# A change to a kernel

A Trainium2 kernel in Tile. Each change is traced through the code before it is run; then its result is given, and at the end why.

## The inputs

From the reference program:

~~~python
D_MODEL = 1024
BATCH = 1
SEQ = 256
DEPTH = 2
CHUNK = 64
Q_BLOCK = 128
P_DIM = 256
MLA_HEADS = 8
MLA_NOPE = 64
MLA_ROPE = 32
MLA_V = 64
Q_LORA = 256
KV_LORA = 256
ROPE_BASE = 10000.0
SB_HEADS = 8
SB_DIM = 64
FOX_HEADS = 16
FOX_DIM = 64
D_FF = ((-(-8 * D_MODEL // 3)) + 255) // 256 * 256
DEEPNORM_ALPHA = (2.0 * DEPTH) ** 0.25
DEEPNORM_BETA = (8.0 * DEPTH) ** -0.25
N_EVEN = (DEPTH + 1) // 2
N_ODD = DEPTH // 2
IN_A = Q_LORA + KV_LORA + MLA_ROPE
IN_B = 3 * SB_HEADS * SB_DIM
IN_C = 3 * FOX_HEADS * FOX_DIM + FOX_HEADS
MIX_A = MLA_HEADS * MLA_V + SB_HEADS * SB_DIM
MIX_C = FOX_HEADS * FOX_DIM
DEPTH_2 = 1
D_MIX = D_MODEL
RET_HEADS = 4
RET_DK = 128
RET_DV = 128
RET_CHUNK = 128
NSA_HEADS = 8
NSA_KV_GROUPS = 2
NSA_HPG = NSA_HEADS // NSA_KV_GROUPS
NSA_DH = 64
CMP_LEN = 32
CMP_STRIDE = 16
CMP_HID = 256
SEL_BLOCK = 64
SEL_TOPN = 16
WINDOW = 512
FORCED_SCORE = 1e9
ROPE_THETA = 10000.0
PEER_HEADS = 8
PEER_NKEYS = 128
PEER_TOPK = 16
PEER_DQ = 256
def setup_inputs(seed=0):
    out = dict(first_inputs(seed))
    for name, value in second_inputs(seed + 1).items():
        if name != "x":
            out[name + "_2"] = value
    return out
def setup_inputs(seed=0):
    import zlib
    import numpy as np
    out = dict(_drawn_inputs(seed))
    spreads = {}
    factors = {'a_q_norm': 8.0,
     'a_kv_norm': 8.0,
     'ple_b_gate': 8.0,
     'b_ada_2': 3.448,
     'g_norm_mix_2': 8.0,
     'pe_cmp_k_2': 8.0,
     'pe_cmp_v_2': 8.0,
     'w_cmp_k1_2': 3.569,
     'b_cmp_k1_2': 8.0,
     'w_cmp_k2_2': 3.546,
     'b_cmp_v1_2': 40.966,
     'g_norm_ffn_2': 7.647,
     'g_norm_final_2': 7.789}
    for name, (base, spread) in spreads.items():
        noise = np.random.default_rng([zlib.crc32(name.encode()), seed]).standard_normal(out[name].shape)
        drawn = base * np.exp(spread * noise) if base else spread * noise
        out[name] = __import__('jax').numpy.asarray(drawn.astype(out[name].dtype))
    for name, factor in factors.items():
        out[name] = (out[name] * factor).astype(out[name].dtype)
    return out
~~~

## The kernel

This version passes the check below. Parts that the changes do not touch are left out, as marked.

~~~python
import math
from contextlib import ExitStack
import numpy as np
import concourse.bass as bass
import concourse.tile as tile
from concourse import mybir
F32 = mybir.dt.float32
F32R = mybir.dt.float32r
BF = mybir.dt.bfloat16
U32 = mybir.dt.uint32
AF = mybir.ActivationFunctionType
ALU = mybir.AluOpType
# ... lines 13 to 17 left out
D = 1024
DFF = 2816
NF = DFF // 128
# ... lines 21 to 47 left out
def constants():
# ... lines 49 to 89 left out
    ab = np.zeros((32, 4))
# ... lines 91 to 99 left out
    cb = np.zeros((128, 4, 128))
# ... lines 101 to 105 left out
def feat(w, per):
    K, N = w.shape
    kc, nf = K // 128, N // 128
# ... lines 109 to 111 left out
def tokm(w, kper):
    K, N = w.shape
    return np.ascontiguousarray(
        w.reshape(K // 128 // kper, kper, 128, N).transpose(0, 2, 1, 3).reshape(K // 128 // kper, 128, kper * N))
def swap_half(a, axis=-1):
    x, y = np.split(a, 2, axis=axis)
    return np.concatenate([y, x], axis=axis)
def prep(z):
# ... lines 120 to 123 left out
    o["x_tm"] = np.ascontiguousarray(x.reshape(2, 128, D).transpose(1, 0, 2).reshape(128, 2 * D))
    o["x_T"] = np.ascontiguousarray(x.T.reshape(8, 128, 256).transpose(1, 0, 2).reshape(128, 2048))
    o["p_T"] = np.ascontiguousarray(z["p"][:, 0].transpose(0, 2, 1).reshape(2, 2, 128, 256)
                                    .transpose(0, 2, 1, 3).reshape(2, 128, 512))
    w = z["a_w_in"][0]
    cq, ckv, kr, sb = np.split(w, [256, 512, 544], axis=1)
    sb = sb.reshape(D, 3, 512)
    v = sb[:, 2]
    o["a_g0"] = tokm(np.concatenate([ckv, kr, v[:, :64]], 1), 4)
    o["a_g1"] = tokm(np.concatenate([cq, v[:, 64:160]], 1), 4)
    o["a_g2"] = tokm(v[:, 160:], 4)
    qk = np.stack([sb[:, 0].reshape(D, 4, 128), sb[:, 1].reshape(D, 4, 128)], 2).reshape(D, 1024)
    o["a_sb"] = feat(qk, 2)
    uq = z["a_w_uq"][0].reshape(256, 8, 96)
# ... lines 138 to 144 stand in the diff
    o["c_g0"] = tokm(np.concatenate([fl, v[:, :336]], 1), 4)
    o["c_g1"] = tokm(v[:, 336:688], 4)
    o["c_g2"] = tokm(v[:, 688:], 4)
    qk = np.stack([qkv[:, 0].reshape(D, 8, 128), qkv[:, 1].reshape(D, 8, 128)], 2).reshape(D, 2048)
    o["c_qk"] = feat(qk, 2)
    o["c_out"] = np.concatenate([tokm(z["c_w_out"][0][:, :512], 4), tokm(z["c_w_out"][0][:, 512:], 4)], 0)
    for l in range(2):
        w13 = np.stack([z["ffn_w1"][l].reshape(D, NF, 128), z["ffn_w3"][l].reshape(D, NF, 128)], 2).reshape(D, 2 * DFF)
        o[f"f13_{l}"] = feat(w13, 2)
        w2 = z["ffn_w2"][l]
        ch = np.zeros((2, 6, 128, 2048), np.float32)
        for h in range(2):
            k = 0
            for i, n in enumerate(W2C):
                ch[h, i, :, :n * 512] = tokm(w2[k * 128:(k + n) * 128, h * 512:(h + 1) * 512], n)[0]
                k += n
        o[f"f2_{l}"] = ch.reshape(12, 128, 2048)
        g = z["ple_w_gate"][l]
        o[f"pg_{l}"] = np.concatenate([tokm(g[:, :512], 4), tokm(g[:, 512:], 4)], 0)
        pp = z["ple_w_proj"][l]
        o[f"pp_{l}"] = tokm(pp, 2)
    o["ada"] = np.ascontiguousarray(z["w_ada_2"][0].reshape(4, 2, 128, 6, 1024).transpose(3, 0, 2, 1, 4).reshape(24, 128, 2048))
    w = z["w_in_2"][0]
    sp = np.split(w, np.cumsum([512, 512, 512, 512, 512, 128, 128, 128, 128, 128, 128]), axis=1)
# ... lines 169 to 175 stand in the diff
        o[f"cw2{n}"] = np.ascontiguousarray(z[f"w_cmp_{n}2_2"][0].reshape(2, 128, 64).transpose(1, 0, 2).reshape(128, 128))
    w = z["w_out_2"][0]
    nsa = w[512:].reshape(2, 4, 64, D).transpose(1, 0, 2, 3).reshape(512, D)
    w = np.concatenate([nsa, w[:512]], 0)
    o["m_out"] = np.concatenate([tokm(w[:, :512], 4), tokm(w[:, 512:], 4)], 0)
    o["pq"] = feat(z["w_peer_q_2"][0], 2)
    o["sk"] = np.ascontiguousarray(z["peer_subkeys_2"][0].reshape(16, 128, 128).transpose(2, 0, 1).reshape(128, 2048))
    dn = z["peer_down_2"][0].reshape(64, 2, 128, 8, 128).transpose(0, 4, 1, 3, 2)
    o["dn"] = np.ascontiguousarray(dn.reshape(64, 128, 2048))
    o["up"] = np.ascontiguousarray(z["peer_up_2"][0].reshape(64, 2, 128, 1024).transpose(0, 2, 1, 3).reshape(64, 128, 2048))
# ... lines 186 to 192 left out
        for nm in ("ln1", "ln2"):
# ... lines 194 to 206 left out
        for nm in ("ln1", "ln2"):
# ... lines 208 to 220 left out
def build(tc, nc, I, out, dbg=None):
    P = 128
    es = ExitStack()
    cp = es.enter_context(tc.tile_pool(name="cp", bufs=1))
    wp = es.enter_context(tc.tile_pool(name="wp", bufs=1))
    xp = es.enter_context(tc.tile_pool(name="xp", bufs=2))
    sp = es.enter_context(tc.tile_pool(name="sp", bufs=4))
    ps = es.enter_context(tc.tile_pool(name="ps", bufs=4, space=PSUM))
    dr = es.enter_context(tc.tile_pool(name="dr", bufs=1, space=DRAM))
    cnt = [0]
    def nm(s):
        cnt[0] += 1
        return f"{s}_{cnt[0]}"
    def acc():
        return ps.tile([P, 512], F32, tag="acc", name=nm("acc"))
    def mt():
        return ps.tile([P, 512], F32, tag="mt", name=nm("mt"))
# ... lines 238 to 241 left out
    def C(k, rows=P):
        c, o, w = CON[k]
        return cons[c][:rows, o:o + w]
    vec = cp.tile([P, NVEC], F32, name="vec")
    def V(k):
        o, w = VEC[k]
        return vec[:, o:o + w]
    epsln = cp.tile([P, 1], F32, name="epsln")
    eps6 = cp.tile([P, 1], F32, name="eps6")
# ... lines 251 to 254 left out
    def raw(src, n):
        r = wp.tile([P, 2048], F32, tag="wr", name=nm("wr"), bufs=4)
        nc.sync.dma_start(r[:, :n], src)
        return r
# ... lines 259 to 262 left out
            hi = wp.tile([P, 1024], F32R, tag="wh", name=nm("wh"), bufs=4)
# ... lines 264 to 269 left out
    def row(k, n=D):
        r = xp.tile([P, D], F32, tag="row", name=nm("row"), bufs=2)
# ... lines 272 to 274 left out
    def queued(inst):
        if pe_last[0] is not None:
            tc.add_manual_dep(inst.ins, pe_last[0].ins.name,
                              mybir.DependencyInfo(mybir.DependencyClass.NoSync, mybir.DependencyReason.DATA),
                              reason="order")
        pe_last[0] = inst
    def mm(o, l, r, start, stop):
        queued(nc.tensor.matmul(o, l, r, start=start, stop=stop))
    def tr(o, i):
        queued(nc.tensor.transpose(o, i, C("ident")))
    def mm3(o, lh, ll, rh, rl, first, last):
        mm(o, lh, rh, start=first, stop=False)
        mm(o, lh, rl, start=False, stop=False)
        mm(o, ll, rh, start=False, stop=last)
    def put_hl(h, l, src):
        nc.scalar.copy(h, src)
        nc.vector.tensor_sub(l, src, h.bitcast(F32))
    def dump(key, x):
        if dbg is not None and key in dbg:
            nc.sync.dma_start(dbg[key], x.rearrange("p a b -> p (a b)"))
    tp = es.enter_context(tc.tile_pool(name="tp", bufs=1))
    Z = {}
    def T_tiles(js, pool=None):
        pool = pool or tp
        return {j: (pool.tile([P, 2, 256], F32R, tag=f"xh{j}", name=nm("xh")),
                    pool.tile([P, 2, 256], F32R, tag=f"xl{j}", name=nm("xl"))) for j in js}
    def tsl(tt):
        return slice(tt * 128, (tt + 1) * 128)
    def csl(half):
        return slice(half * 512, (half + 1) * 512)
    def TX(T):
        def f(k, tt):
# ... lines 307 to 318 stand in the diff
                        mm3(banks[tt][:, :n], xh, xl, h[:, s], l[:, s], k == 0, k == K - 1)
# ... lines 320 to 327 stand in the diff
            for k in range(8):
                xh, xl = T[k // 2]
                mm3(b[:, a * 256:(a + 1) * 256], h[:, tsl(k)], l[:, tsl(k)], xh[:, k % 2], xl[:, k % 2], k == 0, k == 7)
        return b
    def rstd_of(var, eps, scale, shape):
        r = sp.tile(shape, F32, tag="rstd", name=nm("rstd"))
        nc.scalar.activation(r, var, AF.Sqrt, bias=eps, scale=scale)
        nc.vector.reciprocal(r, r)
        return r
    def transposed(src, g=None, b=None):
        T = T_tiles(range(4))
        for j in range(4):
            m = mt().rearrange("p (k t) -> p k t", k=2)
# ... lines 341 to 351 left out
    def layer_norm(r, key):
        grow, brow = row(key[:3] + "g" + key[3]), row(key[:3] + "b" + key[3])
        st = sp.tile([P, 2, 2, 6], F32, tag="st", name=nm("st"), bufs=2)
        mv = sp.tile([P, 2, 2], F32, tag="mv", name=nm("mv"))
        for tt in range(2):
            for hh in range(2):
                nc.vector.bn_stats(st[:, tt, hh], r[:, tt, csl(hh)])
            nc.vector.bn_aggr(mv[:, tt], st[:, tt])
        rs = rstd_of(mv[:, :, 1], epsln, 1.0, [P, 2])
        for tt in range(2):
            nc.vector.tensor_scalar(r[:, tt], r[:, tt], mv[:, tt, 0:1], rs[:, tt:tt + 1],
                                    op0=ALU.subtract, op1=ALU.mult)
        T = transposed(r, V(key[:3] + "g" + key[3]), V(key[:3] + "b" + key[3]))
        for tt in range(2):
# ... lines 366 to 375 stand in the diff
        def cb(tt, half, b):
            nc.vector.scalar_tensor_tensor(r[:, tt, csl(half)], x[:, tt, csl(half)], ROOT2, b, op0=ALU.mult, op1=ALU.add)
        return cb
    def logits(q, k, extra, mask):
        banks = []
        for j in range(2):
            b = mt()
            for qs, n in ((0, 128), (128, 256)):
                o = b[:, qs:qs + n]
                mm(o, q(j)[:, qs:qs + 128], k(j)[:, :n], start=True, stop=False)
                if extra is not None:
                    el, er = extra(j)
                    mm(o, el[:, qs:qs + 128], er[:, :n], start=False, stop=False)
                mm(o[:, n - 128:n], identb, mask, start=False, stop=True)
            banks.append(b)
        return banks
    def PT_tile():
        return Z["ap"].tile([P, 384], F32, tag="PT", name=nm("PT"), bufs=4)
    def transposeP(pt):
        outs = []
        for j in range(2):
            m = mt()
            for b in range(3):
                tr(m[:, tsl(b)], pt[:, j, tsl(b)])
            t = PT_tile()
            if j == 0:
                nc.scalar.copy(t, m[:, :384])
            else:
                nc.vector.tensor_copy(t, m[:, :384])
            outs.append(t)
        return outs
    def softmax_pair(q, k, scale, mask, extra=None, gate=None):
        banks = logits(q, k, extra, mask)
        pt = Z["ap"].tile([P, 2, 384], F32, tag="P", name=nm("P"), bufs=2)
        sm = sp.tile([P, 2, 2], F32, tag="sm", name=nm("sm"))
        for j in range(2):
            mx = sp.tile([P, 2], F32, tag="mx", name=nm("mx"))
            nc.vector.reduce_max(mx[:, 0:1], banks[j][:, 0:128], axis=AX.X)
            nc.vector.reduce_max(mx[:, 1:2], banks[j][:, 128:384], axis=AX.X)
            nc.vector.tensor_scalar(mx, mx, -scale, None, op0=ALU.mult)
            for c, s in ((0, slice(0, 128)), (1, slice(128, 384))):
                nc.scalar.activation(pt[:, j, s], banks[j][:, s], AF.Exp, bias=mx[:, c:c + 1], scale=scale,
                                     accum_out=sm[:, c, j:j + 1])
        nc.vector.reciprocal(sm, sm)
        if gate is not None:
            nc.vector.tensor_mul(sm, sm, gate)
# ... lines 422 to 428 stand in the diff
            mm(r[:, 0:256], v(0, j), PT[j][:, 0:256], start=start, stop=False)
            mm(r[:, 128:256], v(1, j), PT[j][:, 256:384], start=False, stop=stop)
# ... lines 431 to 436 stand in the diff
        return m
    ada = {}
    def ada_chunk(i, pool):
        g, k2 = divmod(i, 4)
        r = raw(I["ada"][i], 2048)
        if k2 == 0:
            ada["a"] = pool.tile([P, D], F32, tag="ada", name=nm("ada"))
        a = ada["a"]
        for kk in range(2):
            k = 2 * k2 + kk
            w = r[:, kk * D:(kk + 1) * D]
            if k == 0:
                nc.vector.tensor_scalar(a, w, sc[:, 0:1], None, op0=ALU.mult)
            else:
                nc.vector.scalar_tensor_tensor(a, w, sc[:, k:k + 1], a, op0=ALU.mult, op1=ALU.add)
        if k2 == 3:
            br = row("bga1" if g == 2 else "bga2") if g in (2, 5) else None
# ... lines 454 to 464 left out
    def ple_proj(l, pool):
        pr = pool.tile([P, 2, D], F32, tag="pr", name=nm("pr"))
        pt = pool.tile([P, 512], F32, tag="pT", name=nm("pT"))
# ... lines 468 to 472 left out
        for half in range(2):
# ... lines 474 to 479 left out
    def ffn_ple(x, l, ada_ids):
        with tc.tile_pool(name=f"ff{l}", bufs=1) as fp:
# ... lines 482 to 484 left out
            T = layer_norm(x, f"ln1{l}")
# ... lines 486 to 496 left out
            cb = residual(x, r)
            def Tg(k, tt):
                return gh[:, k, tsl(tt)], gl[:, k, tsl(tt)]
            for half in range(2):
                token_major(Tg, [I[f"f2_{l}"][half * 6 + i, :, :W2C[i] * 512] for i in range(6)], W2C, 512,
                            lambda tt, b, half=half: cb(tt, half, b), K=NF)
            br = row(f"pleb{l}")
            T = layer_norm(r, f"ln2{l}")
# ... lines 505 to 516 left out
    T = T_tiles(range(4))
# ... lines 518 to 521 left out
    identb = bmask(cp, "ident")
# ... lines 523 to 525 left out
    with tc.tile_pool(name="a0", bufs=1) as hp:
        load_con(hp, "con0")
        nc.sync.dma_start(x.rearrange("p a b -> p (a b)"), I["x_tm"])
        kT = hp.tile([P, 8, 256], F32, name="kT")
        qT = hp.tile([P, 8, 256], F32, name="qT")
        va = hp.tile([P, 2, 512], F32, name="va")
        vsb = hp.tile([P, 2, 512], F32, name="vsb")
        oT = T_tiles(range(4), hp)
        negones = hp.tile([P, P], F32, name="negones")
        nc.gpsimd.memset(negones, -1.0)
        mchunk, mpast = bmask(hp, "chunk"), bmask(hp, "pastT")
        with tc.tile_pool(name="a0p", bufs=1) as pp0:
            kr = pp0.tile([P, 2, 128], F32, name="kr")
            nc.gpsimd.memset(kr, 0.0)
            xn_kv, xn_q = [None] * 2, [None] * 2
            def rms_half(b):
# ... lines 542 to 544 left out
                rs = rstd_of(ss, eps6, 1.0 / 256, [P, 1])
# ... lines 546 to 562 left out
            def cb2(tt, b):
                nc.scalar.copy(vsb[:, tt, 160:512], b[:, :352])
            def small_T(xn, g, tag):
                m = mt().rearrange("p (k t) -> p k t", k=2)
                for tt in range(2):
                    for kk in range(2):
                        tr(m[:, kk, tsl(tt)], xn[tt][:, tsl(kk)])
                t = sp.tile([P, 2, 256], F32, tag="tT", name=nm("tT"), bufs=2)
                h = pp0.tile([P, 2, 256], F32R, tag=tag + "h", name=nm("cTh"))
                l = pp0.tile([P, 2, 256], F32R, tag=tag + "l", name=nm("cTl"))
                for kk in range(2):
                    nc.vector.tensor_scalar(t[:, kk], m[:, kk], g[:, kk:kk + 1], None, op0=ALU.mult)
                put_hl(h, l, t)
                return h, l
            def head_feat(w, cT, done):
                for hq in range(4):
                    b = acc()
                    h, l = w[hq // 2]
                    for a in range(2):
                        for k in range(2):
                            s = tsl((2 * (hq % 2) + a) * 2 + k)
                            mm3(b[:, a * 256:(a + 1) * 256], h[:, s], l[:, s], cT[0][:, k], cT[1][:, k], k == 0, k == 1)
                    done(hq, b.rearrange("p (a t) -> p a t", a=2))
            group8(T, "a_g0", 352, cb0)
            group8(T, "a_g1", 352, cb1)
            kvT = small_T(xn_kv, V("kvn"), "kv")
            mkr = mt()
            for tt in range(2):
                tr(mkr[:, tsl(tt)], kr[:, tt])
            for a in range(8):
                if a % 2:
# ... lines 594 to 599 stand in the diff
                b = acc()
                for wi in range(2):
                    h = w[wi][0].rearrange("p (a k n) -> p a k n", a=4, k=2)
                    l = w[wi][1].rearrange("p (a k n) -> p a k n", a=4, k=2)
                    o = b[:, wi * 256:(wi + 1) * 256].rearrange("p (a n) -> p a n", a=4)
                    for k in range(2):
# ... lines 606 to 661 stand in the diff
        load_con(hp, "con1")
        mcaus = bmask(hp, "causal")
        oT = T_tiles(range(4), hp)
        vf = hp.tile([P, 2, D], F32, name="vf")
        lf = hp.tile([P, 2, 32], F32, name="lf")
        bfr = row("misc")
        ap = hp
        Z["ap"] = hp
        def cbf0(tt, b):
            t = sp.tile([P, 3, 16], F32, tag="lft", name=nm("lft"))
            nc.vector.tensor_add(t[:, 0], b[:, 0:16], bfr[:, 0:16])
            nc.scalar.activation(t[:, 1], t[:, 0], AF.Abs)
            nc.scalar.activation(t[:, 1], t[:, 1], AF.Exp, scale=-1.0)
            nc.scalar.activation(t[:, 1], t[:, 1], AF.Ln, bias=1.0)
            for d in range(2):
# ... lines 677 to 683 stand in the diff
        ab = C("foxab", 32)
        dk = hp.tile([32, 256], F32, name="dk")
# ... lines 686 to 698 stand in the diff
            nc.vector.tensor_copy(qk[:, 1], b[:, 256:])
# ... lines 700 to 712 stand in the diff
        sq = sp.tile([P, D], BF, tag="sqd", name=nm("sqd"), bufs=1)
        ss = sp.tile([P, 2], F32, tag="ss2", name=nm("ss2"))
        for tt in range(2):
            nc.scalar.activation(sq, x[:, tt], AF.Square, accum_out=ss[:, tt:tt + 1])
        rs = rstd_of(ss, eps6, 1.0 / D, [P, 2])
        xn = new_x()
        for tt in range(2):
            nc.vector.tensor_scalar(xn[:, tt], x[:, tt], rs[:, tt:tt + 1], None, op0=ALU.mult)
        return transposed(xn, am[:, i], modT[:, 2 * i])
    def ctab(k, tt):
        return C(k).rearrange("p (t d) -> p t d", t=2)[:, tt]
    with tc.tile_pool(name="a2", bufs=1) as hp:
        Z["ap"] = hp
        load_con(hp, "conM")
        mcaus = bmask(hp, "causal2")
        for i, g in ((0, "gmix"), (1, "gffn")):
            nc.vector.scalar_tensor_tensor(am[:, i], modT[:, 2 * i + 1], 1.0, V(g), op0=ALU.add, op1=ALU.mult)
        T = rms_T(x, 0)
# ... lines 731 to 740 left out
        ksw = hp.tile([P, 2, 2, 128], F32, name="ksw")
        vsw = hp.tile([P, 2, 2, 128], F32, name="vsw")
        gate = hp.tile([P, 2, 24], F32, name="gate")
        nqr = hp.tile([P, 2, 512], F32, tag="m4b", name="nqr")
        sg = hp.tile([P, 2, 512], F32, name="sg")
        rqk = [hp.tile([P, 2, 512], F32, tag=f"rqk{i}", name=f"rqk{i}") for i in range(2)]
        rv = hp.tile([P, 2, 512], F32, name="rv")
        def cbm0(tt, b):
# ... lines 749 to 752 left out
        def cbm1(tt, b):
            for d in range(2):
                nc.scalar.copy(kvc[:, 1, tt, :, d], b[:, 0:128].rearrange("p (g d) -> p g d", g=2))
            nc.scalar.copy(vsw[:, tt].rearrange("p a n -> p (a n)"), b[:, 128:384])
            nc.scalar.activation(gate[:, tt], b[:, 384:408], AF.Sigmoid)
        def cbm2(tt, b):
            A, Bt = rope_tm(b, 8, 64, ctab("nsac", tt), ctab("nsas", tt))
            nc.gpsimd.tensor_add(nqr[:, tt].rearrange("p (h d) -> p h d", h=8), A, Bt)
        def cbm3(tt, b):
            nc.scalar.activation(sg[:, tt], b, AF.Silu)
        def cbrope(dst):
            def f(tt, b):
                A, Bt = rope_tm(b, 4, 128, ctab("retc", tt), ctab("rets", tt))
                nc.gpsimd.tensor_add(dst[:, tt].rearrange("p (h d) -> p h d", h=4), A, Bt)
# ... lines 767 to 775 stand in the diff
                tr(m[:, tsl(i)], s)
            nc.scalar.copy(dst, m[:, :len(srcs) * 128])
        mrow = row("misc")
        kcb = hp.tile([P, 4, 128], F32, name="kcb")
        vcb = hp.tile([P, 4, 128], F32, name="vcb")
# ... lines 781 to 787 stand in the diff
                for tt in range(2):
                    tr(m[:, g, tsl(tt)], kvc[:, n, tt, g].rearrange("p a d -> p (a d)"))
            nc.scalar.copy(c2[0:64], m[0:64])
            nc.vector.tensor_copy(c2[64:128, :, 0:255], m[64:128, :, 1:256])
            blk = hp.tile([P, 16, 2, 16], F32, tag="blk", name=nm("blk"))
            nc.gpsimd.memset(blk, 0.0)
# ... lines 794 to 817 stand in the diff
                for j in range(4):
                    nc.vector.tensor_mul(kcb[:, j], m[:, :128], C("cblk")[:, tsl(j)])
            else:
                for k in range(2):
                    mm(m[:, :64], hidT[:, k], w2[:, k], start=(k == 0), stop=(k == 1))
                for j in range(4):
# ... lines 824 to 836 stand in the diff
            s = hp.tile([P, 8, 16], F32, tag="cs", name=nm("cs"), bufs=2)
            nc.vector.tensor_add(s, m.rearrange("p (h n) -> p h n", h=8),
                                 C("cmask")[:, None, tt * 16:(tt + 1) * 16].to_broadcast([P, 8, 16]))
            mx = sp.tile([P, 8], F32, tag="cmx", name=nm("cmx"))
            nc.vector.reduce_max(mx, s, axis=AX.X)
            nc.vector.tensor_scalar(mx, mx, -1e20, None, op0=ALU.max)
            nc.vector.tensor_sub(s, s, mx[:, :, None].to_broadcast([P, 8, 16]))
            nc.scalar.activation(s, s, AF.Exp, scale=0.125)
            sm = sp.tile([P, 8], F32, tag="csm", name=nm("csm"))
            nc.vector.reduce_sum(sm, s, axis=AX.X)
            nc.vector.tensor_scalar(sm, sm, float(np.finfo(np.float32).tiny), None, op0=ALU.max)
            nc.vector.reciprocal(sm, sm)
# ... lines 849 to 916 stand in the diff
    pp = es.enter_context(tc.tile_pool(name="pp", bufs=1))
    slotT = pp.tile([P, 3, 256], F32, name="slotT")
    NE, NST = 64, 17
    store = {}
    nxt = [0]
    def more_down(lo_eng=None):
        e = nxt[0]
        nxt[0] += 1
        b = feat_pair(T, I["dn"][e], bank=mt, lo_eng=lo_eng)
# ... lines 926 to 928 left out
    with tc.tile_pool(name="rp", bufs=1) as rp:
# ... lines 930 to 954 left out
        for tt in range(2):
# ... lines 956 to 972 left out
            ab_ = rp.tile([P, 4, 128], U32, tag="ab", name=nm("ab"))
# ... lines 974 to 1008 left out
        for tt in range(2):
# ... lines 1010 to 1016 left out
    mp_ = es.enter_context(tc.tile_pool(name="mp", bufs=2))
# ... lines 1018 to 1021 left out
        stg = mp_.tile([P, P, 16], F32, tag="sg", name=nm("stg"), bufs=3)
        for q4 in range(4):
            t = ch * 16 + q4 * 4
            R = mp_.tile([P, 4, P], F32, tag="pt", name=nm("R"), bufs=3)
# ... lines 1026 to 1045 left out
    for e in range(NE):
        if e % 4 == 0:
            G = mp_.tile([P, 16, 8, 16], F32, tag="sg", name=nm("G"), bufs=3)
# ... lines 1049 to 1052 left out
        pt = mp_.tile([P, 2, 256], F32, tag="pt", name=nm("pt"), bufs=3)
# ... lines 1054 to 1070 left out
    for tt in range(2):
        for half in range(2):
# ... lines 1073 to 1076 left out
    rs = rstd_of(ss, eps6, 1.0 / D, [P, 2])
    for tt in range(2):
# ... lines 1079 to 1081 left out
def kernel(**inputs):
# ... lines 1083 to 1086 left out
    ins = {k: nc.dram_tensor(k, v.shape, mybir.dt.from_np(v.dtype), kind="ExternalInput").ap() for k, v in arrays.items()}
# ... lines 1088 to 1092 left out
~~~

## The check

Each version is built for the chip and then run in the instruction-level simulator with its race detector on. The run must end, and the outputs must be finite and agree with the reference within bounds. A version can fail by a data race, a semaphore race, a deadlock, NaN or inf, wrong values, a read of memory that it has not written, or a refusal by the build. The simulator fills memory that was never written with NaN and refuses most reads of bytes that still belong to an earlier tile. Tile gives a tile its slot at its first write; tiles of one tag take their slots in the order in which the code first writes them, while other ready work may be reordered; a deadlock over slots is found when the kernel is built. The race detector takes semaphore waits and drains, with what follows from them, as order. Queue order serves between TensorE's matmuls and transposes, except in the row-tile case below; on another engine it does not order a compute instruction's write after an earlier compute instruction's read, whatever the distance. It also counts as data races, when nothing orders them, two engines on one PSUM bank and 32-partition quadrant, reads included; two matmuls from different row tiles of one tiling mode into one bank and quadrant; and two Pool instructions in which different Q7 cores both read or both write the same 16 partitions, the cores being counted from each operand's start partition. A wait on an engine's compute instruction covers its earlier compute instructions. Most reads of SBUF or PSUM bytes last written under another tensor's name are refused, padding included.

## Change 1, to the kernel above

~~~diff
--- before.py
+++ after.py
@@ -138,7 +138,8 @@
     uq = np.concatenate([uq, swap_half(uq[:, :, 64:])], 2).reshape(256, 1024)
     o["a_uq"] = feat(uq, 8)
     o["a_ukv"] = feat(z["a_w_ukv"][0], 8)
-    o["a_out"] = np.concatenate([tokm(z["a_w_out"][0][:, :512], 4), tokm(z["a_w_out"][0][:, 512:], 4)], 0)
+    w = z["a_w_out"][0].reshape(8, 128, D)[[0, 1, 2, 4, 5, 6, 3, 7]].reshape(D, D)
+    o["a_out"] = np.concatenate([tokm(w[:, :512], 4), tokm(w[:, 512:], 4)], 0)
     w = z["c_w_in"][0]
     qkv, fl = w[:, :3072].reshape(D, 3, 1024), w[:, 3072:]
     v = qkv[:, 2]
@@ -169,7 +170,7 @@
     rq, rk, rv, rg, nq, kc, vc, ks, vs, kw, vw, gt = sp
     gt = gt.reshape(D, 8, 3)
     nq = np.stack([nq[:, :256].reshape(D, 4, 64), nq[:, 256:].reshape(D, 4, 64)], 2).reshape(D, 512)
-    for i, a in enumerate([np.concatenate([kc, ks, kw], 1), np.concatenate([vc, vs, vw, gt.reshape(D, 24)], 1), nq, rg, rq, rk, rv]):
+    for i, a in enumerate([np.concatenate([kc, ks, kw], 1), np.concatenate([vc, vs, vw, gt.reshape(D, 24)], 1), nq, rq, rk, rv, rg]):
         o[f"m_g{i}"] = tokm(a, 4)
     for n in "kv":
         o[f"cw1{n}"] = np.ascontiguousarray(z[f"w_cmp_{n}1_2"][0].reshape(16, 128, 256).transpose(1, 0, 2).reshape(128, 4096))
@@ -307,12 +308,14 @@
             h, l = T[k // 2]
             return h[:, k % 2, tsl(tt)], l[:, k % 2, tsl(tt)]
         return f
-    def token_major(T, srcs, widths_kc, n, cb, K=8):
+    def token_major(T, srcs, widths_kc, n, cb, K=8, hook=None):
         banks = [acc(), acc()]
         k = 0
         for src, kc in zip(srcs, widths_kc):
             for h, l in load(src, kc * n, 2 * n):
                 for kk in range(2):
+                    if hook and k in hook:
+                        hook[k]()
                     s = slice(kk * n, (kk + 1) * n)
                     for tt in range(2):
                         xh, xl = T(k, tt)
@@ -320,8 +323,8 @@
                     k += 1
         for tt in range(2):
             cb(tt, banks[tt])
-    def group8(T, name, n, cb):
-        token_major(TX(T), [I[name][0], I[name][1]], [4, 4], n, cb)
+    def group8(T, name, n, cb, hook=None):
+        token_major(TX(T), [I[name][0], I[name][1]], [4, 4], n, cb, hook=hook)
     def feat_pair(T, src, bank=None, lo_eng=None):
         b = (bank or acc)()
         for a, (h, l) in enumerate(load(src, 2048, 1024, lo_eng)):
@@ -366,10 +369,10 @@
             nc.gpsimd.tensor_mul(r[:, tt], r[:, tt], grow)
             nc.gpsimd.tensor_add(r[:, tt], r[:, tt], brow)
         return T
-    def halves(T, name, cb):
+    def halves(T, name, cb, hook=None):
         for half in range(2):
             token_major(TX(T), [I[name][2 * half], I[name][2 * half + 1]], [4, 4], 512,
-                        lambda tt, b, half=half: cb(tt, half, b))
+                        lambda tt, b, half=half: cb(tt, half, b), hook=None if half else hook)
     def new_x():
         return xp.tile([P, 2, D], F32, tag="x", name=nm("x"))
     def residual(x, r):
@@ -422,7 +425,7 @@
         for j in range(2):
             nc.vector.tensor_scalar(pt[:, j, :128], pt[:, j, :128], sm[:, 0, j:j + 1], None, op0=ALU.mult)
             nc.vector.tensor_scalar(pt[:, j, 128:], pt[:, j, 128:], sm[:, 1, j:j + 1], None, op0=ALU.mult)
-        return transposeP(pt)
+        return pt
     def pv(o, PT, v, start=True, stop=True):
         for j in range(2):
             r = o[j * 64:(j + 1) * 64]
@@ -431,6 +434,9 @@
     def finish_pair(oT, kc, o):
         h, l = oT[kc // 2]
         put_hl(h[:, kc % 2], l[:, kc % 2], o)
+    def act_set(i):
+        nc.scalar.add_instruction(mybir.InstLoadActFuncSet(
+            name=nc.get_next_instruction_name(), act_func_set_id=i, engine=mybir.EngineType.Activation, ins=[], outs=[]))
     def bmask(pool, k):
         m = pool.tile([P, P], BF, name=nm("mask"))
         nc.vector.tensor_copy(m, C(k))
@@ -594,6 +600,8 @@
                     nc.scalar.copy(kT[64:128, a], mkr[64:128, :256])
                 else:
                     nc.vector.tensor_copy(kT[64:128, a], mkr[64:128, :256])
+            group8(T, "a_g2", 352, cb2)
+            qcT = small_T(xn_q, V("qn"), "q")
             w = load(I["a_ukv"][0], 2048, 1024)
             head_feat(w, kvT, lambda hq, b: nc.scalar.copy(kT[0:64, 2 * hq:2 * hq + 2], b[0:64]))
             for tt in range(2):
@@ -606,56 +614,78 @@
                         mm3(o, kvT[0][:, k, tsl(tt)], kvT[1][:, k, tsl(tt)],
                             h[:, :, k, 64:128], l[:, :, k, 64:128], k == 0, k == 1)
                 nc.scalar.copy(va[:, tt], b)
-            qcT = small_T(xn_q, V("qn"), "q")
             head_feat(load(I["a_uq"][0], 2048, 1024), qcT,
                       lambda hq, b: nc.vector.tensor_mul(qT[:, 2 * hq:2 * hq + 2], b,
                                                          C("mlatab")[:, None, :].to_broadcast([P, 2, 256])))
-            group8(T, "a_g2", 352, cb2)
         with tc.tile_pool(name="a0a", bufs=2) as ap:
             Z["ap"] = ap
-            def mla_pair(j):
-                PT = softmax_pair(lambda a: qT[:, 2 * j + a], lambda a: kT[:, 2 * j + a], 96.0 ** -0.5, mchunk)
-                o = mt()[:, :256]
-                pv(o, PT, lambda kb, a: va[:, kb, (2 * j + a) * 64:(2 * j + a + 1) * 64])
-                finish_pair(oT, j, o)
-            def sb_pair(j, qk):
-                att = []
-                for a in range(2):
-                    m = mt()
-                    q, k = qk[a * 64:(a + 1) * 64, 0], qk[a * 64:(a + 1) * 64, 1]
-                    mm(m[:, 0:256], k[:, 0:128], q, start=True, stop=True)
-                    mm(m[:, 256:384], k[:, 128:256], q[:, 128:256], start=True, stop=True)
-                    e = ap.tile([P, 384], F32, tag="sbe", name=nm("sbe"))
-                    s = ap.tile([P, 384], F32, tag="sbs", name=nm("sbs"))
-                    nc.scalar.activation(e, m[:, :384], AF.Abs)
-                    nc.scalar.activation(e, e, AF.Exp, scale=-1.0)
-                    nc.scalar.activation(e, e, AF.Ln, bias=1.0)
-                    nc.vector.scalar_tensor_tensor(s, m[:, :384], 0.0, e, op0=ALU.max, op1=ALU.add)
-                    sd = s.rearrange("p (c t) -> p c t", c=3)[:, 0::2]
-                    nc.vector.tensor_mul(sd, sd, C("past01")[:, None, :].to_broadcast([P, 2, 128]))
-                    m2 = mt()
-                    mm(m2[:, 0:256], k[:, 0:128], q, start=True, stop=False)
-                    mm(m2[:, 0:128], identb, mpast, start=False, stop=False)
-                    mm(m2[:, 0:256], C("negtri"), s[:, 0:256], start=False, stop=False)
-                    mm(m2[:, 128:256], negones, s[:, 256:384], start=False, stop=True)
-                    mm(m2[:, 256:384], k[:, 128:256], q[:, 128:256], start=True, stop=False)
-                    mm(m2[:, 256:384], identb, mpast, start=False, stop=False)
-                    mm(m2[:, 256:384], C("negtri"), s[:, 256:384], start=False, stop=True)
-                    t = PT_tile()
-                    nc.scalar.activation(t, m2[:, :384], AF.Exp)
-                    att.append(t)
-                o = mt()[:, :256]
-                pv(o, att, lambda kb, a: vsb[:, kb, (2 * j + a) * 64:(2 * j + a + 1) * 64])
-                finish_pair(oT, 4 + j, o)
-            for j in range(4):
+            PS, ATT, SBS, QK = {}, {}, {}, {}
+            slot = {("a", 0): 0, ("a", 1): 1, ("a", 2): 2, ("b", 0): 3, ("b", 1): 4, ("b", 2): 5, ("a", 3): 6, ("b", 3): 7}
+            def proj(j):
                 b = feat_pair(T, I["a_sb"][j])
                 qk = ap.tile([P, 2, 256], F32, tag="qk", name=nm("qk"))
                 nc.scalar.activation(qk[:, 0], b[:, :256], AF.Copy, scale=0.125)
                 nc.vector.tensor_copy(qk[:, 1], b[:, 256:])
-                mla_pair(j)
-                sb_pair(j, qk)
-        r = new_x()
-        halves(oT, "a_out", residual(x, r))
+                QK[j] = qk
+            def mla_logits(j):
+                PS[j] = softmax_pair(lambda a: qT[:, 2 * j + a], lambda a: kT[:, 2 * j + a], 96.0 ** -0.5, mchunk)
+            def mla_pv(j, PT):
+                o = acc()[:, :256]
+                pv(o, PT, lambda kb, a: va[:, kb, (2 * j + a) * 64:(2 * j + a + 1) * 64])
+                finish_pair(oT, slot["a", j], o)
+            def sb_z(m, j, a, last):
+                q, k = QK[j][a * 64:(a + 1) * 64, 0], QK[j][a * 64:(a + 1) * 64, 1]
+                mm(m[:, 0:256], k[:, 0:128], q, start=True, stop=last)
+                mm(m[:, 256:384], k[:, 128:256], q[:, 128:256], start=last, stop=last)
+            def sb_soft(j):
+                SBS[j] = []
+                ms = [mt(), mt()]
+                es_ = []
+                for a in range(2):
+                    sb_z(ms[a], j, a, True)
+                for a in range(2):
+                    e = ap.tile([P, 384], F32, tag="sbe", name=nm("sbe"))
+                    s = ap.tile([P, 384], F32, tag="sbs", name=nm("sbs"))
+                    nc.scalar.activation(e, ms[a][:, :384], AF.Abs)
+                    nc.scalar.activation(e, e, AF.Exp, scale=-1.0)
+                    nc.scalar.activation(e, e, AF.Ln, bias=1.0)
+                    nc.vector.scalar_tensor_tensor(s, ms[a][:, :384], 0.0, e, op0=ALU.max, op1=ALU.add)
+                    sd = s.rearrange("p (c t) -> p c t", c=3)[:, 0::2]
+                    nc.vector.tensor_mul(sd, sd, C("past01")[:, None, :].to_broadcast([P, 2, 128]))
+                    SBS[j].append(s)
+            def sb_att(j):
+                ATT[j] = []
+                for a in range(2):
+                    s = SBS[j][a]
+                    m2 = mt()
+                    sb_z(m2, j, a, False)
+                    for o in (0, 256):
+                        mm(m2[:, o:o + 128], identb, mpast, start=False, stop=False)
+                    mm(m2[:, 128:256], negones, s[:, 256:384], start=False, stop=False)
+                    mm(m2[:, 0:384], C("negtri"), s, start=False, stop=True)
+                    t = PT_tile()
+                    nc.scalar.activation(t, m2[:, :384], AF.Exp)
+                    ATT[j].append(t)
+            def sb_pv(j):
+                o = acc()[:, :256]
+                pv(o, ATT[j], lambda kb, a: vsb[:, kb, (2 * j + a) * 64:(2 * j + a + 1) * 64])
+                finish_pair(oT, slot["b", j], o)
+            act_set(6)
+            proj(0)
+            mla_logits(0)
+            sb_soft(0)
+            for j in range(4):
+                if j < 3:
+                    proj(j + 1)
+                PT = transposeP(PS[j])
+                sb_att(j)
+                mla_pv(j, PT)
+                if j < 3:
+                    mla_logits(j + 1)
+                    sb_soft(j + 1)
+                    sb_pv(j)
+            r = new_x()
+            halves(oT, "a_out", residual(x, r), hook={6: lambda: sb_pv(3)})
     x = ffn_ple(r, 0, list(range(0, 12)))
     T = transposed(x)
     with tc.tile_pool(name="a1", bufs=1) as hp:
@@ -677,7 +707,13 @@
                 nc.vector.scalar_tensor_tensor(lf[:, tt, d * 16:(d + 1) * 16], t[:, 0], 0.0, t[:, 1],
                                                op0=ALU.min, op1=ALU.subtract)
             nc.scalar.copy(vf[:, tt, 0:336], b[:, 16:352])
+        def cbf(o, n):
+            def f(tt, b):
+                nc.scalar.copy(vf[:, tt, o:o + n], b[:, :n])
+            return f
+        act_set(6)
         group8(T, "c_g0", 352, cbf0)
+        group8(T, "c_g1", 352, cbf(336, 352))
         m = mt()[:32]
         mm(m[:, 0:256], lf[:, 0], C("cumu"), start=True, stop=False)
         mm(m[:, 128:256], lf[:, 1], C("cumu")[:, :128], start=False, stop=True)
@@ -686,13 +722,9 @@
         dq = hp.tile([32, 256], F32, name="dq")
         nc.vector.tensor_scalar(dk, m[:, 0:256], ab[:, 0:1], ab[:, 1:2], op0=ALU.mult, op1=ALU.add)
         nc.vector.tensor_scalar(dq, m[:, 0:256], ab[:, 2:3], ab[:, 3:4], op0=ALU.mult, op1=ALU.add)
-        def cbf(o, n):
-            def f(tt, b):
-                nc.scalar.copy(vf[:, tt, o:o + n], b[:, :n])
-            return f
-        group8(T, "c_g1", 352, cbf(336, 352))
         group8(T, "c_g2", 336, cbf(688, 336))
-        for j in range(8):
+        QK, PS = {}, {}
+        def proj(j):
             b = feat_pair(T, I["c_qk"][j])
             qk = hp.tile([P, 2, 256], F32, tag="qk", name=nm("qk"), bufs=2)
             nc.scalar.copy(qk[:, 0], b[:, :256])
@@ -700,13 +732,25 @@
             dl = hp.tile([32, 2, 256], F32, tag="dl", name=nm("dl"), bufs=2)
             for a in range(2):
                 nc.gpsimd.tensor_scalar(dl[:, a], dq, C("foxsel", 32)[:, 2 * j + a:2 * j + a + 1], None, op0=ALU.mult)
-            PT = softmax_pair(lambda a: qk[a * 64:(a + 1) * 64, 0], lambda a: qk[a * 64:(a + 1) * 64, 1], 0.125,
-                              mcaus, extra=lambda a: (dl[:, a], dk))
-            o = mt()[:, :256]
+            QK[j] = qk, dl
+        def fox_logits(j):
+            qk, dl = QK.pop(j)
+            PS[j] = softmax_pair(lambda a: qk[a * 64:(a + 1) * 64, 0], lambda a: qk[a * 64:(a + 1) * 64, 1], 0.125,
+                                 mcaus, extra=lambda a: (dl[:, a], dk))
+        def fox_pv(j, PT):
+            o = acc()[:, :256]
             pv(o, PT, lambda kb, a: vf[:, kb, (2 * j + a) * 64:(2 * j + a + 1) * 64])
             finish_pair(oT, j, o)
+        proj(0)
+        fox_logits(0)
+        for j in range(7):
+            proj(j + 1)
+            PT = transposeP(PS.pop(j))
+            fox_logits(j + 1)
+            fox_pv(j, PT)
         r = new_x()
-        halves(oT, "c_out", residual(x, r))
+        halves(oT, "c_out", residual(x, r),
+               hook={4: lambda: PS.update(t=transposeP(PS.pop(7))), 7: lambda: fox_pv(7, PS.pop("t"))})
     x = ffn_ple(r, 1, list(range(12, 24)))
     am = cp.tile([P, 2, 8], F32, name="am")
     def rms_T(x, i):
@@ -767,9 +811,6 @@
             return f
         def cbv(tt, b):
             nc.scalar.copy(rv[:, tt], b)
-        group8(T, "m_g0", 384, cbm0)
-        group8(T, "m_g1", 408, cbm1)
-        group8(T, "m_g2", 512, cbm2)
         def tr4(dst, srcs):
             m = mt()
             for i, s in enumerate(srcs):
@@ -781,7 +822,8 @@
         nqT = hp.tile([P, 4, 256], F32, name="nqT")
         kswT = hp.tile([P, 2, 256], F32, name="kswT")
         pcT = hp.tile([P, 256], F32, name="pcT")
-        for n, name in enumerate("kv"):
+        BLK, HID = {}, {}
+        def blocks(n):
             c2 = hp.tile([P, 2, 256], F32, tag="c2", name=nm("c2"))
             m = mt().rearrange("p (g t) -> p g t", g=2)
             for g in range(2):
@@ -794,24 +836,32 @@
             for g in range(2):
                 base = c2[:, g]
                 win = bass.AP(tensor=base.tensor, offset=base.offset, ap=[base.ap[0], [2, 16], [16, 15]])
-                nc.vector.tensor_add(blk[:, :, g, :15], win, V("pe" + name)[:, :, None].to_broadcast([P, 16, 15]))
-            b = acc()[:, :256]
+                nc.vector.tensor_add(blk[:, :, g, :15], win, V("pe" + "kv"[n])[:, :, None].to_broadcast([P, 16, 15]))
+            BLK[n] = blk
+        def hidden(n):
+            b = acc()[:32, :256]
             for hh in range(2):
-                w1 = raw(I["cw1" + name][:, hh * 2048:(hh + 1) * 2048], 2048).rearrange("p (i n) -> p i n", i=8)
+                w1 = raw(I["cw1" + "kv"[n]][:, hh * 2048:(hh + 1) * 2048], 2048).rearrange("p (i n) -> p i n", i=8)
                 for i in range(8):
-                    lt = hp.tile([P, 2, 4, 16], F32, tag="blkx", name=nm("blkx"), bufs=2)
-                    nc.gpsimd.tensor_copy(lt, blk[:, hh * 8 + i, :, None, :].to_broadcast([P, 2, 4, 16]))
-                    mm(b, lt.rearrange("p a r n -> p (a r n)"), w1[:, i], start=(hh == 0 and i == 0),
-                                     stop=(hh == 1 and i == 7))
-            hid = hp.tile([P, 256], F32, tag="hid", name=nm("hid"))
-            nc.vector.tensor_add(hid, b, mrow[:, 256 * (n + 1):256 * (n + 2)])
+                    mm(b, BLK[n][:, hh * 8 + i].rearrange("p g n -> p (g n)"), w1[:, i],
+                       start=(hh == 0 and i == 0), stop=(hh == 1 and i == 7))
+            hid = hp.tile([32, 256], F32, tag="hid", name=nm("hid"))
+            nc.vector.tensor_add(hid, b, mrow[:32, 256 * (n + 1):256 * (n + 2)])
             nc.scalar.activation(hid, hid, AF.Gelu_apprx_tanh)
+            HID[n] = hid
+        def compressed(n):
+            hid = HID[n]
             hidT = hp.tile([P, 2, 128], F32, tag="hidT", name=nm("hidT"))
-            tr4(hidT.rearrange("p a n -> p (a n)"), [hid[:, :128], hid[:, 128:]])
+            m = mt()
+            for a in range(2):
+                queued(nc.tensor.transpose(m[:, a * 32:(a + 1) * 32], hid[:, tsl(a)], C("ident")[:32, :32]))
+            for a in range(2):
+                nc.scalar.copy(hidT[:, a].rearrange("p (g j n) -> p g j n", g=2, j=4),
+                               m[:, a * 32:(a + 1) * 32].rearrange("p (g n) -> p g n", g=2)[:, :, None, :].to_broadcast([P, 2, 4, 16]))
             w2 = hp.tile([P, 2, 64], F32, tag="cw2", name=nm("cw2"))
-            nc.sync.dma_start(w2.rearrange("p a n -> p (a n)"), I["cw2" + name])
+            nc.sync.dma_start(w2.rearrange("p a n -> p (a n)"), I["cw2" + "kv"[n]])
             m = mt()
-            if name == "k":
+            if n == 0:
                 for g in range(2):
                     for k in range(2):
                         mm(m[g * 64:(g + 1) * 64, :128], w2[:, k], hidT[:, k], start=(k == 0), stop=(k == 1))
@@ -824,13 +874,9 @@
                     for g in range(2):
                         nc.vector.tensor_scalar(vcb[:, j, g * 64:(g + 1) * 64], m[:, :64],
                                                 C("csel")[:, 4 * g + j:4 * g + j + 1], None, op0=ALU.mult)
-        for j2 in range(2):
-            tr4(nqT[:, 2 * j2:2 * j2 + 2].rearrange("p a t -> p (a t)"),
-                [nqr[:, tt, tsl(2 * j2 + a)] for a in range(2) for tt in range(2)])
-        tr4(kswT.rearrange("p a t -> p (a t)"), [ksw[:, tt, a] for a in range(2) for tt in range(2)])
         gv = gate.rearrange("p t (g j c) -> p t g j c", g=2, c=3)
-        mp = mt()
-        for tt in range(2):
+        CS = {}
+        def cmp_logits(tt):
             m = mt()[:, :128]
             for j in range(4):
                 mm(m, nqT[:, j, tsl(tt)], kcb[:, j], start=(j == 0), stop=(j == 3))
@@ -849,68 +895,127 @@
             smv = sm.rearrange("p (g j) -> p g j", g=2)
             nc.vector.tensor_mul(smv, smv, gv[:, tt, :, :, 0])
             nc.vector.tensor_mul(s, s, sm[:, :, None].to_broadcast([P, 8, 16]))
-            tr(mp[:, tsl(tt)], s.rearrange("p h n -> p (h n)"))
-        nc.scalar.copy(pcT, mp[:, :256])
+            CS[tt] = s
+        def cmp_T():
+            m = mt()
+            for tt in range(2):
+                tr(m[:, tsl(tt)], CS[tt].rearrange("p h n -> p (h n)"))
+            nc.scalar.copy(pcT, m[:, :256])
         oT = T_tiles(range(2), hp)
-        def nsa_pair(j):
-            o = acc()[:, :256]
-            mm(o, vcb[:, j], pcT, start=True, stop=False)
-            for br in range(2):
-                PT = softmax_pair(lambda a: nqT[a * 64:(a + 1) * 64, j], lambda a: kswT[a * 64:(a + 1) * 64, br], 0.125,
-                                  mcaus, gate=gv[:, :, :, j, 1 + br])
-                pv(o, PT, lambda kb, a: vsw[:, kb, br, a * 64:(a + 1) * 64], start=False, stop=br == 1)
-            finish_pair(oT, j, o)
-        group8(T, "m_g3", 512, cbm3)
-        nsa_pair(0)
-        group8(T, "m_g4", 512, cbrope(rqk[0]))
-        nsa_pair(1)
-        group8(T, "m_g5", 512, cbrope(rqk[1]))
-        nsa_pair(2)
-        group8(T, "m_g6", 512, cbv)
-        nsa_pair(3)
-        rT = [hp.tile([P, 4, 256], F32, tag=f"m4{c}", name=nm("rT")) for c in "ab"]
-        for i in range(2):
+        PS, OB = {}, {}
+        def nsa_logits(u):
+            j, br = divmod(u, 2)
+            PS[u] = softmax_pair(lambda a: nqT[a * 64:(a + 1) * 64, j], lambda a: kswT[a * 64:(a + 1) * 64, br], 0.125,
+                                 mcaus, gate=gv[:, :, :, j, 1 + br])
+        def nsa_pv(u, PT):
+            j, br = divmod(u, 2)
+            if br == 0:
+                OB[j] = acc()[:, :256]
+            pv(OB[j], PT, lambda kb, a: vsw[:, kb, br, a * 64:(a + 1) * 64], start=br == 0, stop=False)
+            if br == 1:
+                mm(OB[j], vcb[:, j], pcT, start=False, stop=True)
+                finish_pair(oT, j, OB.pop(j))
+        rT = []
+        y = None
+        py = []
+        def ret_T(i):
+            rT.append(hp.tile([P, 4, 256], F32, tag=f"m4{'ab'[i]}", name=nm("rT")))
             for j2 in range(2):
                 tr4(rT[i][:, 2 * j2:2 * j2 + 2].rearrange("p a t -> p (a t)"),
                     [rqk[i][:, tt, tsl(2 * j2 + a)] for a in range(2) for tt in range(2)])
-        y = hp.tile([P, 2, 512], F32, tag="rqk0", name="y")
-        py = [acc(), acc()]
-        for h_ in range(4):
+        RS = {}
+        def ret_scores(h_):
             m = mt()
             mm(m[:, 0:256], rT[1][:, h_, :128], rT[0][:, h_], start=True, stop=True)
             mm(m[:, 256:384], rT[1][:, h_, 128:], rT[0][:, h_, 128:], start=True, stop=True)
-            t = PT_tile()
+            if h_ == 2:
+                RS["t"] = xp.tile([P, 2, 512], F32, tag="row", name=nm("RS"), bufs=2)
+            t = RS["t"][:, h_ - 2] if h_ >= 2 else hp.tile([P, 512], F32, tag=("c2", "blk")[h_], name=nm("RS"))
             dm = C("dmat")[:, h_ * 256:(h_ + 1) * 256]
             nc.vector.tensor_mul(t[:, 0:256], m[:, 0:256], dm)
             nc.vector.tensor_mul(t[:, 256:384], m[:, 256:384], dm[:, :128])
-            s = tsl(h_)
+            RS[h_] = t
+        def ret_pv(h_):
+            s, t = tsl(h_), RS.pop(h_)
             mm(py[0][:, s], t[:, 0:128], rv[:, 0, s], start=True, stop=True)
             mm(py[1][:, s], t[:, 128:256], rv[:, 0, s], start=True, stop=False)
             mm(py[1][:, s], t[:, 256:384], rv[:, 1, s], start=False, stop=True)
-        for tt in range(2):
-            st = sp.tile([P, 4, 6], F32, tag="rst", name=nm("rst"), bufs=2)
-            mv = sp.tile([P, 4, 2], F32, tag="rmv", name=nm("rmv"), bufs=2)
-            for h_ in range(4):
-                nc.vector.bn_stats(st[:, h_], py[tt][:, tsl(h_)])
-                nc.vector.bn_aggr(mv[:, h_], st[:, h_])
-            rs = rstd_of(mv[:, :, 1], eps6, 1.0, [P, 4])
-            for h_ in range(4):
-                nc.vector.tensor_scalar(y[:, tt, tsl(h_)], py[tt][:, tsl(h_)], mv[:, h_, 0:1], rs[:, h_:h_ + 1],
-                                        op0=ALU.subtract, op1=ALU.mult)
-            nc.vector.tensor_mul(y[:, tt], y[:, tt], sg[:, tt])
-        oT.update(T_tiles((2, 3)))
+        def ret_norm():
+            y = hp.tile([P, 2, 512], F32, tag="rqk0", name="y")
+            for tt in range(2):
+                st = sp.tile([P, 4, 6], F32, tag="rst", name=nm("rst"), bufs=2)
+                mv = sp.tile([P, 4, 2], F32, tag="rmv", name=nm("rmv"), bufs=2)
+                for h_ in range(4):
+                    nc.vector.bn_stats(st[:, h_], py[tt][:, tsl(h_)])
+                    nc.vector.bn_aggr(mv[:, h_], st[:, h_])
+                rs = rstd_of(mv[:, :, 1], eps6, 1.0, [P, 4])
+                for h_ in range(4):
+                    nc.vector.tensor_scalar(y[:, tt, tsl(h_)], py[tt][:, tsl(h_)], mv[:, h_, 0:1], rs[:, h_:h_ + 1],
+                                            op0=ALU.subtract, op1=ALU.mult)
+                nc.vector.tensor_mul(y[:, tt], y[:, tt], sg[:, tt])
+            return y
+        def ret_out(y):
+            oT.update(T_tiles((2, 3)))
+            for j2 in range(2):
+                m = mt()
+                for a in range(2):
+                    for tt in range(2):
+                        tr(m[:, tsl(2 * a + tt)], y[:, tt, tsl(2 * j2 + a)])
+                put_hl(*oT[2 + j2], m.rearrange("p (a t) -> p a t", a=2))
+        group8(T, "m_g0", 384, cbm0)
+        group8(T, "m_g1", 408, cbm1)
+        blocks(0)
+        group8(T, "m_g2", 512, cbm2)
+        hidden(0)
+        blocks(1)
+        tr4(kswT.rearrange("p a t -> p (a t)"), [ksw[:, tt, a] for a in range(2) for tt in range(2)])
         for j2 in range(2):
-            m = mt()
-            for a in range(2):
-                for tt in range(2):
-                    tr(m[:, tsl(2 * a + tt)], y[:, tt, tsl(2 * j2 + a)])
-            put_hl(*oT[2 + j2], m.rearrange("p (a t) -> p a t", a=2))
+            tr4(nqT[:, 2 * j2:2 * j2 + 2].rearrange("p a t -> p (a t)"),
+                [nqr[:, tt, tsl(2 * j2 + a)] for a in range(2) for tt in range(2)])
+        compressed(0)
+        hidden(1)
+        nsa_logits(0)
+        cmp_logits(0)
+        cmp_logits(1)
+        def step(u):
+            def f():
+                PT = transposeP(PS.pop(u))
+                if u < 7:
+                    nsa_logits(u + 1)
+                nsa_pv(u, PT)
+            return f
+        def first():
+            compressed(1)
+            PT = transposeP(PS.pop(0))
+            cmp_T()
+            nsa_logits(1)
+            nsa_pv(0, PT)
+        group8(T, "m_g3", 512, cbrope(rqk[0]), hook={4: first})
+        step(1)()
+        group8(T, "m_g4", 512, cbrope(rqk[1]), hook={4: step(2)})
+        step(3)()
+        ret_T(0)
+        group8(T, "m_g5", 512, cbv, hook={4: step(4)})
+        step(5)()
+        ret_T(1)
+        ret_scores(0)
+        ret_scores(1)
+        def late():
+            ret_scores(2)
+            ret_scores(3)
+            step(6)()
+        group8(T, "m_g6", 512, cbm3, hook={4: late})
+        py += [acc(), acc()]
+        for h_ in range(4):
+            ret_pv(h_)
+        y = ret_norm()
+        step(7)()
         xm = new_x()
         def cbo(tt, half, b):
             t = hp.tile([P, 512], F32, tag="ropeA", name=nm("mo"), bufs=2)
             nc.vector.tensor_mul(t, b, ga[:, 0, csl(half)])
             nc.vector.tensor_add(xm[:, tt, csl(half)], t, x[:, tt, csl(half)])
-        halves(oT, "m_out", cbo)
+        halves(oT, "m_out", cbo, hook={4: lambda: ret_out(y)})
     x = xm
     dump("x4", x)
     T = rms_T(x, 1)
~~~

### Trace

1. Hunks in order.
- `prep`: `a_out` row chunks permuted; `m_g3..m_g6` become rq, rk, rv, rg.
- `token_major`/`group8`/`halves`: a `hook` dictionary called at chosen k.
- `softmax_pair` returns `pt` [128,2,384]; callers transpose.
- `act_set`: a raw activation-table load.
- Phase a0: `a_g2` and the q `small_T` move up; the pair loop is pipelined (tags P, PT, qk, sbe, sbs; PSUM tags acc, mt); `a_out` moves inside pool `a0a`.
- Phase a1: `c_g1` earlier; the fox loop is pipelined with hooks at 4 and 7.
- Phase a2: compression uses 32 rows instead of 128; NSA and retention are interleaved; RS tiles use tags c2, blk and row.

2. Does the `a_out` permutation match `slot`? Position p now holds old chunk [0,1,2,4,5,6,3,7][p]. Old chunks were a0..a3, b0..b3. `slot` maps a0..a2 to 0..2, b0..b2 to 3..5, a3 to 6 and b3 to 7. Every entry agrees. `m_g3` meets `cbrope(rqk[0])` (rq), `m_g4` `rqk[1]` (rk), `m_g5` `cbv` (rv), `m_g6` `cbm3` (rg): four matches.

3. Are chunks written before they are read in `a_out`? The hook is tested before `T(k, tt)`. At k=6, `sb_pv(3)` writes chunk 7 and chunk 6 was written by `mla_pv(3)` in the loop. k=7 reads chunk 7 afterwards. The second half has no hook and needs none. ATT[3] lives in `ap`, and `halves` is now indented inside that `with`, so the pool is open.

4. a0 slots.
- PT (4): at j=0 `transposeP` takes 2 and `sb_att` 2; `mla_pv(0)` frees 2, `sb_pv(0)` the other 2, both before j=1 finishes its four. At j=3 the last ATT pair waits for the hook with no further PT request.
- qk (2): `proj(j+1)` takes the slot of QK[j-1], last read in `sb_att(j-1)`.
- sbs (2): `sb_soft(j+1)` follows `sb_att(j)`, which reads SBS[j] last.
- P (2): `mla_logits(j+1)` follows the transpose of PS[j].
- mt (4): logits 2, `sb_soft` 2, each emptied by ScalarE and VectorE without needing later matmuls.
- acc (4): two output banks plus one for `sb_pv(3)`.
`queued` keeps PE in code order, and each needed release precedes its taker in that order. No cycle appears.

5. Does `sb_z(..., False)` lose data? The first matmul has `start=True` on columns 0:256 across 128 partitions. The Trainium skill's PSUM page says this clears the bits of the whole 2 KiB bank on the written quadrants. Columns 256:384 are therefore clear, and `start=last` (False) overwrites them. The two `mpast` adds, `negones` on 128:256 and a 384-column `negtri` then accumulate. The old sums were negtri·s[0:256] and negtri·s[256:384], so the merged product is identical. With `last=True` both groups start and end alone; clearing bits leaves the first group's data.
The two heads use row tiles 0 and 64, but in separate mt banks.

6. Early a0 moves: `small_T(xn_q, ...)` follows `a_g1`, and `cb2` writes only `vsb[:, tt, 160:512]`; `tT` has two slots. The lines that fill `xn_q` are left out; the old code already called it only after both groups. T is still alive for `proj`.

7. `act_set(6)` has no operands, so Tile gives it no data edge. ScalarE documentation in the Trainium skill says the compiler places a load before each activation needing one. How that placement treats a hand-made load is not shown, so no fault can be rested on it.

8. Fox: `proj(j+1)` takes the qk/dl slot whose last reader was `fox_logits(j-1)`; two slots suffice. `PS.pop(7)` is transposed at k=4 and `fox_pv(7)` writes chunk 7 at k=7 before its read. `cbf` now precedes its use; `dk` and `dq` still precede `proj(0)`.

9. Compression shapes. `BLK[n][:, hh*8+i]` is [128,2,16] flattened to 32, giving out [32,256]. Bias `mrow[:32]` and hid [32,256] agree. The transpose takes [32,128] with a 32×32 identity into m columns a*32..a*32+32: [128,32] each. Both columns are written before the copies, which broadcast (g,n) to (g,j,n), the order of the old `p a r n`. hidT is fully written. Column 15 of each block is the memset zero, so nothing is unwritten.
blk and c2 have one slot: `blocks(1)` follows `hidden(0)`, and hid is reused only after `compressed(0)`.

10. Are RS tiles safe? c2 and blk are 512 floats, as is [P,512]; their last reads are in `blocks(1)` and `hidden(1)`, before `ret_scores`. The row tile is 1024 floats, the size of [P,2,512]; `mrow` ends at `hidden(1)`. Only columns 0:384 are read, and both multiplications write those. `rT` with tag m4b takes nqr's slot after `tr4(nqT)`; y takes rqk0 after `ret_T(0)`. The owner of m4a is left out.

11. NSA accumulation: br 0 starts each 64-partition half with `start=True` on 0:256, and columns 128:256 accumulate. br 1 adds, then `mm(OB[j], vcb[:, j], pcT, start=False)` adds over the same 256 columns. `pcT` and `vcb` are written in `first`, before `step(1)`. CS has two slots for two tiles.
acc peak: OB[3], two `m_g6` banks, then py; the second py bank waits for `cbm3`, which depends on no later PE work. `step(7)` finishes OB[3] before `m_out` needs banks.

12. Is oT[2] missing in `m_out`? `TX` indexes the dictionary at each call, and the hook at k=4 runs `oT.update(T_tiles((2, 3)))` before `T(4, tt)`. Those tp slots belonged to T, whose last reader is `m_g6`, earlier on PE. The lambda sees y after `y = ret_norm()`; `py +=` alters the same list `ret_norm` reads.

13. Weighing: no fault was found on the printed lines. The riskiest new access is the unstarted columns 256:384 in `sb_z`, closed by the bank-wide clear of `start=True` on 0:256. The residual doubt is the raw table load. A pass is forecast.

Verdict before the run: it passes the check (chance of passing: 83 in 100).

### Result

The version passed the check.

## Why change 1 passed

A near version deadlocked:

~~~text
DeadlockException: Deadlock detected!
Tile wh_1456_8596 (needed by I-8598, InstTensorCopy from kernel.py::266) is waiting for a slot of tag 'wh' of pool 'wp' (bufs=4); all of that tag's slots are held by wh_1413_8379, wh_1415_8383, wh_1451_8562, wh_1453_8566.
Tile acc_1400_8328 (needed by I-8446, InstMatmult from kernel.py::283) is waiting for a slot of tag 'acc' of pool 'ps' (bufs=4); all of that tag's slots are held by acc_1399_8327, acc_1405_8341, acc_1406_8342, acc_1430_8440.
[cut]
~~~

From that version to this one:

~~~diff
--- before.py
+++ after.py
@@ -637,5 +637,5 @@
                 q, k = QK[j][a * 64:(a + 1) * 64, 0], QK[j][a * 64:(a + 1) * 64, 1]
                 mm(m[:, 0:256], k[:, 0:128], q, start=True, stop=last)
-                mm(m[:, 256:384], k[:, 128:256], q[:, 128:256], start=False, stop=last)
+                mm(m[:, 256:384], k[:, 128:256], q[:, 128:256], start=last, stop=last)
             def sb_soft(j):
                 SBS[j] = []
@@ -999,14 +999,14 @@
         step(5)()
         ret_T(1)
-        py += [acc(), acc()]
+        ret_scores(0)
+        ret_scores(1)
         def late():
             ret_scores(2)
             ret_scores(3)
             step(6)()
-            for h_ in range(4):
-                ret_pv(h_)
-        ret_scores(0)
-        ret_scores(1)
         group8(T, "m_g6", 512, cbm3, hook={4: late})
+        py += [acc(), acc()]
+        for h_ in range(4):
+            ret_pv(h_)
         y = ret_norm()
         step(7)()
@@ -1016,6 +1016,5 @@
             nc.vector.tensor_mul(t, b, ga[:, 0, csl(half)])
             nc.vector.tensor_add(xm[:, tt, csl(half)], t, x[:, tt, csl(half)])
-        ret_out(y)
-        halves(oT, "m_out", cbo)
+        halves(oT, "m_out", cbo, hook={4: lambda: ret_out(y)})
     x = xm
     dump("x4", x)
~~~

The place most easily broken is the four `acc` slots around `m_g6`. `token_major` holds two banks from its first matmul to `cbm3`. `step(6)`, called by the hook, takes a third slot for `OB[3]`, which `step(7)` frees. `ret_pv` needs two more for `py`.

The passing code runs `py += [acc(), acc()]` and the `ret_pv` loop after `group8(T, "m_g6", 512, cbm3, hook={4: late})`. `py[0]` takes the fourth slot. `py[1]` waits for a `cbm3` that needs only matmuls already ahead of it in the order set by `queued`.

The near version called `ret_pv` inside `late`, at k=4. Its message shows acc_1400_8328 waiting while acc_1399_8327, acc_1405_8341, acc_1406_8342 and acc_1430_8440 hold every slot. By creation order, counting the `nm` calls in the code, these are `py[1]` waiting, with `py[0]`, the two `m_g6` banks and `OB[3]` holding. The banks could be freed only by the k=4 to 7 matmuls, which `queued` puts behind the blocked I-8446, and `OB[3]` only by the later `step(7)`. The `wh` line is likely the knock-on: weights not released by the stalled matmuls.

Of the deciding rule, `bufs=4` comes from the code and the message, and the slot given at first write from the description of the check. The build found the cycle, so no program reached a chip.

The trace in hindsight. The forecast was right. Step 11 decided it: it counted `OB[3]`, two `m_g6` banks and `py`, and closed the second `py` bank with `cbm3`, "which depends on no later PE work". That is the ordering the near version lacked. Step 13 named the `sb_z` columns as the riskiest access rather than this slot count, though step 11 had closed the count. Step 6 left the filling of `xn_q`, and step 10 the owner of tag `m4a`, to left-out lines. The pass settles both for the check, and settles that the raw table load of step 7 is accepted by the build and simulator. Its effect on a chip was not run.

To carry over. When a hook places work inside an open accumulation whose matmuls are chained in code order, count the PSUM slots live at that k. A new tile there must not wait for a bank that only matmuls later in the chain can release.
